# A change to a kernel

A Trainium2 kernel in raw Bass. Each change is traced through the code before it is run; then its result is given, and at the end why.

## The inputs

From the reference program:

~~~python
D_MODEL = 1024
BATCH = 1
SEQ = 256
DEPTH = 2
N_A_LAYERS = DEPTH // 2
N_B_LAYERS = DEPTH - N_A_LAYERS
PLE_DIM = 256
SSM_DIM = D_MODEL
SSM_GROUP_DIM = 16
SSM_GROUPS = SSM_DIM // SSM_GROUP_DIM
SSM_STATE = 64
SSM_CHUNK = 128
N_HEADS = 8
HEAD_DIM = 64
Q_BLOCK = 128
REL_BUCKETS = 32
REL_MAX_EXACT = REL_BUCKETS // 2
REL_MAX_DIST = 128
D_FF = 2816
CONV_WIDTH = 3
NEG_INF = -1e30
EPS = 1e-6
A_HEADS = 8
A_KV_HEADS = 2
A_WIDTH = A_HEADS * HEAD_DIM
A_KV_WIDTH = A_KV_HEADS * HEAD_DIM
IDX_HEADS = 4
IDX_DIM = 64
IDX_SCALE = (IDX_HEADS * IDX_DIM) ** -0.5
TOPK_MAX = 256
POOL_WINDOWS = (2, 4, 8, 16)
POOL_GROUP = 128
POOL_WIDTH = POOL_GROUP * len(POOL_WINDOWS)
EVEN_MIX_WIDTH = A_WIDTH + POOL_WIDTH
EVEN_IN_COLS = A_WIDTH + 2 * A_KV_WIDTH + IDX_HEADS * IDX_DIM + IDX_DIM + IDX_HEADS + POOL_WIDTH
C_HEADS = 16
C_WIDTH = C_HEADS * HEAD_DIM
D_FF_2 = -(-8 * D_MODEL // (3 * 256)) * 256
N_EVEN = (DEPTH + 1) // 2
N_ODD = DEPTH // 2
def setup_inputs(seed=0):
    out = dict(first_inputs(seed))
    for name, value in second_inputs(seed + 1).items():
        if name != "x":
            out[name + "_2"] = value
    return out
def setup_inputs(seed=0):
    import zlib
    import numpy as np
    out = dict(_drawn_inputs(seed))
    spreads = {}
    factors = {'ssm_norm': 3.835,
     'ssm_lambda_re': 8.0,
     'lambda_q1': 3.418,
     'lambda_k1': 4.62,
     'lambda_q2': 2.94,
     'lambda_k2': 4.326,
     'ple_norm': 3.691,
     'ev_q_norm_g_2': 8.0,
     'ev_k_norm_g_2': 8.0}
    for name, (base, spread) in spreads.items():
        noise = np.random.default_rng([zlib.crc32(name.encode()), seed]).standard_normal(out[name].shape)
        drawn = base * np.exp(spread * noise) if base else spread * noise
        out[name] = __import__('jax').numpy.asarray(drawn.astype(out[name].dtype))
    for name, factor in factors.items():
        out[name] = (out[name] * factor).astype(out[name].dtype)
    return out
~~~

## The kernel

This version passes the check below. Parts that the changes do not touch are left out, as marked.

~~~python
import math
from contextlib import ExitStack
import numpy as np
import concourse.bass as bass
from concourse import mybir
P = 128
D = 1024
T = 256
KT = D // P
TT = T // P
FF = 2816
STEPS = FF // (2 * P)
GROUPS, GDIM, STATE = 64, 16, 64
PAIRS = GROUPS // 2
# ... lines 15 to 20 left out
ROUND = 1.5 * 2.0 ** 23
LAM_INIT = 0.8 - 0.6 * math.exp(-0.3)
TWO_PI = 6.2831850
RING = 6
SPLIT = 3
QUARTERS = 4
STAGES = [("w_in", 4), ("glu", 8), ("ffn0", 3 * STEPS), ("ple0", 5), ("kvq", 12), ("wo", 4),
          ("ffn1", 3 * STEPS), ("ple1", 5), ("evin", 7), ("evout", 4), ("ffn2", 3 * STEPS),
          ("qkv", 12), ("out", 4), ("ffn3", 3 * STEPS)]
START, BANK, N_SLOTS, _u = {}, {}, 0, 0
for _name, _n in STAGES:
    START[_name], BANK[_name] = N_SLOTS, _u
# ... lines 33 to 49 left out
class Count:
    def __init__(self, sem):
        self.sem, self.n, self.i, self.per = sem, 0, None, 0
    def value(self):
        return self.n if self.i is None else self.i * self.per + self.n
    def enter(self, i, per):
        self.i, self.per, self.base = i, per, self.n
    def leave(self, turns):
        assert self.n - self.base == self.per, (self.n - self.base, self.per)
        self.n, self.i = self.base + self.per * turns, None
class Counts:
    def __init__(self, eng, sems):
        self.eng, self.sems, self.c = eng, sems, {}
    def of(self, name):
        if name not in self.c:
            self.c[name] = Count(self.sems(name))
        return self.c[name]
    def up(self, ins, name):
        c = self.of(name)
        c.n += 1
        ins.then_inc(c.sem, 1)
    def up_and_wait(self, ins, name):
        self.up(ins, name)
        self.eng.wait_ge(self.of(name).sem, self.of(name).value())
    def tell(self, name):
        c = self.of(name)
        c.n += 1
        self.eng.sem_inc(c.sem, 1)
    def wait(self, name, k=1):
        c = self.of(name)
        c.n += k
        self.eng.wait_ge(c.sem, c.value())
    def enter(self, i, **per):
        for name, k in per.items():
            self.of(name).enter(i, k)
        self.looped = list(per)
    def leave(self, turns):
        for name in self.looped:
            self.of(name).leave(turns)
def program(nc, a, out):
# ... lines 90 to 92 left out
    with ctx:
        def sb(name, shape, dt=f32):
            return ctx.enter_context(nc.sbuf_tensor(name, shape, dt))
        ring = sb("ring", [P, RING, 2048])
        with nc.sbuf_tensor("s5_work", [P, 2, SPLIT, 2048], f32) as s5_work:
# ... lines 98 to 106 left out
        with nc.sbuf_tensor("mix_r", [P, MIX], f32r) as mix_r:
            pass
        mix = sb("mix", [P, MIX])
        with nc.sbuf_tensor("s5_cm", [P, 2, 2, PAIRS, 32], f32) as s5_cm:
# ... lines 111 to 113 left out
        up = [ctx.enter_context(nc.psum_tensor(f"up{i}", [P, 2, T], f32)) for i in range(2)]
# ... lines 115 to 124 left out
        def sem(name):
            if name not in sems:
                sems[name] = ctx.enter_context(nc.semaphore(name))
            return sems[name]
        ring_full = [sem(f"ring_full{i}") for i in range(RING)]
        DMAS = ["par", "x", "s5_par", "s5_mat", "s5_c", "s5_t", "pe0", "pe1", "bias_oh", "bias_w",
                "bias_r", "halves", "causal", "stickmask", "outd"]
        dma = {n: sem(f"dma_{n}") for n in DMAS}
# ... lines 133 to 136 left out
                v = mix[:, at:at + n]
                if len(shape) == 2:
                    v = v.rearrange("p (a b) -> p a b", a=shape[0])
                if len(shape) == 3:
                    v = v.rearrange("p (a b c) -> p a b c", a=shape[0], b=shape[1])
                views.append(v)
                at += n
            assert at <= MIX, at
            return views
        (s_cs, s_sn, s_in, s_k0, s_y, s_tmat, s_prep, s_small, s_r) = carve(
            (PAIRS, P), (PAIRS, P), (2, 2, KT * P), (KT, P), (2, T), (P,), (3, PAIRS), (20, PAIRS), (4, P))
        def batches(v):
            return v.rearrange("p (n k a t) -> p n k a t", n=2, k=2, t=P)
        s_z, s_m = batches(s5_work[:, 0, 2]), batches(s5_work[:, 1, 2])
# ... lines 151 to 160 stand in the diff
            return v.rearrange("p (m i q) -> p m i q", m=4, i=2)
        (f_u, f_c, f_gg, f_h, f_pe) = carve((4, 258), (4, T), (2, T), (2, T), (4, T))
        gate_ps, val_ps, h_ps = side[:, 0, 0:T], side[:, 1, 0:T], side[:, 1, T:2 * T]
        (d_k, d_q, d_v, d_bias, d_tmp, d_sq, d_l, d_a, d_at, d_st, d_half) = carve(
            (KT, T), (KT, T), (TT, D), (HEADS, T), (3, 2 * T), (2, 2 * T), (2, 2 * T), (2, T),
            (2, 2 * T), (64,), (P,))
        at = KT * T * 2 + TT * D + HEADS * T + 12 * T + 8 * T + 64 + P
        d_sq_r = mix_r[:, at:at + 4 * T].rearrange("p (a b) -> p a b", a=2)
        d_half_r = mix_r[:, at + 4 * T:at + 4 * T + P]
        assert at + 4 * T + P <= MIX
        d_row = d_a.rearrange("p a b -> p (a b)")[0:HEADS, 0:384]
        d_oh = mix[0:33, 0:384 + HEADS]
        (e_v, e_k, e_q, e_pl, e_tmp, e_sq, e_l, e_a, e_at, e_mask, e_causal, e_w, e_rel, e_st, e_m8,
         e_out, e_cnt, e_pw, e_half, e_u, e_pa) = carve(
# ... lines 175 to 184 left out
        def by_parity(v):
            return v.rearrange("p (j s) -> p s j", s=2)
        def hi(name):
            return opnd[SET[name]][:, 0]
        def lo(name):
            return opnd[SET[name]][:, 1]
        block = ctx.enter_context(nc.Block())
        @block.sync
        def _(sp):
            def load(r, slot):
                sp.dma_start(ring[:, r], a["stream"][slot].rearrange("a p n -> (a p) n")).then_inc(ring_full[r], 16)
            sp.dma_start(par[:], a["par"]).then_inc(dma["par"], 16)
            sp.dma_start(x[:], a["x"]).then_inc(dma["x"], 16)
            for s in range(RING - 1):
# ... lines 199 to 204 stand in the diff
                    sp.wait_ge(sem("w_ready"), i * RING + (r + 1))
                    load(r, bass.ds(i * RING + (RING + r), 1))
            for s in range(RING * (turns + 1), N_SLOTS):
                sp.wait_ge(sem("w_ready"), s - RING + 1)
                load(s % RING, slice(s, s + 1))
            c = Counts(sp, sem)
            for m in range(KT):
                c.wait("x_ready", 8 * 9 + 1 if m == 0 else 1)
                sp.dma_start(out[m], x[:, m]).then_inc(dma["outd"], 16)
            sp.wait_ge(dma["outd"], 16 * KT)
        @block.gpsimd
        def _(pool):
            c = Counts(pool, sem)
            def low_part(s, k=0):
                c.wait("w_hi_ready")
                r, b = (s + k) % RING, (s + k) % SPLIT
                for q in range(QUARTERS):
                    cols = slice(q * 2048 // QUARTERS, (q + 1) * 2048 // QUARTERS)
# ... lines 223 to 228 stand in the diff
                z, m = s_z[:, n % 2], s_m[:, n % 2]
                c.wait("s5_prod", 2)
                if n:
                    c.wait("s5_p", 3)
                c.up(nc.gpsimd.tensor_tensor(z[:, 0], z[:, 0], m[:, 1], ALU.add), "s5_sum")
                c.up(nc.gpsimd.tensor_tensor(z[:, 1], m[:, 0], z[:, 1], ALU.subtract), "s5_sum")
            first = START["glu"] + 2
            c.wait("w_hi_ready", first)
            c.wait("w_ready", first)
            low_part(first)
            def low_parts(first, end):
                turns = (end - first) // RING
                with pool.Fori(0, turns) as i:
                    c.enter(i, w_hi_ready=RING, w_ready=RING)
                    for k in range(RING):
                        low_part(first, k)
                    c.leave(turns)
                for s in range(first + turns * RING, end):
                    low_part(s)
            low_parts(START["glu"] + SPLIT, START["evout"] + SPLIT)
            c.wait("pool_in", 2)
            src, dst = e_u, e_pb
            for g in range(4):
                wdt = 2 ** g
                c.up_and_wait(nc.gpsimd.tensor_tensor(dst[:, g:, 16:], src[:, g:, 16:], src[:, g:, 16 - wdt:16 + T - wdt],
                                                      ALU.add), "pool_step")
                src, dst = dst, e_pa if g % 2 == 0 else e_pb
# ... lines 256 to 259 left out
            pool.wait_ge(sem("pool_step"), c.of("pool_step").value())
            c.up(nc.gpsimd.tensor_tensor(e_cnt, e_cnt, e_u[:, :, 16:], ALU.subtract), "pooled")
            low_parts(START["evout"] + SPLIT, N_SLOTS)
        @block.scalar
        def _(act):
# ... lines 265 to 267 left out
            def high_part(s, i=None):
# ... lines 269 to 272 left out
                c.up(A(w_hi[:, s % SPLIT], ring[:, s % RING], ACT.Copy), "w_hi_ready")
            def high_parts_to(s):
                while ahead[0] <= min(s, N_SLOTS - 1):
                    high_part(ahead[0])
                    ahead[0] += 1
            def new_operand(name, squares=True):
                for m in range(KT):
                    if squares:
                        c.up(A(sq[:, m], x[:, m], ACT.Square), "sq_ready")
                    c.up(A(hi(name)[:, m], x[:, m], ACT.Copy, scale=gain(name, m)), "hi_ready")
            def from_psum(name, m, src, buf, scale=1.0):
                b = buf[:, m % 2]
                if m >= 2:
                    act.wait_ge(sem("lo_ready"), KT * UNIT[name] + m - 1)
                c.up_and_wait(A(b, src, ACT.Copy, scale=scale), "act_step")
                c.up(A(hi(name)[:, m], b, ACT.Copy), "hi_ready")
            def rms(tokens=False):
                nc.scalar.preload_act_table_set("natural_log_exp_and_others")
                c.wait("ssq")
                c.up_and_wait(A(rstd[:], aux[1][:, 0:T], ACT.Ln, scale=1.0 / D, bias=eps), "act_step")
                c.up(A(rstd[:], rstd[:], ACT.Exp, scale=-0.5), "rstd")
                if tokens:
# ... lines 295 to 303 stand in the diff
            c.wait("s5_mu")
            c.up(A(w[:, 8], w[:, 1], ACT.Exp), "mag")
            c.up(A(batch_order(w[:, 9]), pair_order(w[:, 1]), ACT.Exp, scale=2.0), "mag")
            c.wait("s5_turn")
            c.up(A(w[:, 6], w[:, 4], ACT.Sin, scale=TWO_PI), "s5_sc")
# ... lines 309 to 314 stand in the diff
            for m in range(KT):
                c.up(A(sq[:, m], x[:, m], ACT.Square), "sq_ready")
            high_parts_to(2)
# ... lines 318 to 329 stand in the diff
                c.up_and_wait(A(s_cs[:, q], s_sn[:, q], ACT.Sin, scale=TWO_PI / 2), "s5_sin")
                c.up(A(s_sn[:, q], s_sn[:, q], ACT.Sin, scale=TWO_PI), "s5_sin")
                c.up_and_wait(A(s_cs[:, q], s_cs[:, q], ACT.Square), "s5_sin")
                c.up(A(s_cs[:, q], s_cs[:, q], ACT.Copy, scale=-2.0, bias=1.0), "s5_tables")
            def decay(n):
                if n:
                    c.wait("s5_scan", 2)
# ... lines 337 to 342 stand in the diff
            c.wait("k0_ps")
            act.wait_ge(sem("s5_zero"), 2)
# ... lines 345 to 354 stand in the diff
                c.up_and_wait(A(b, b, ACT.Gelu_apprx_tanh), "act_step")
                c.up(A(hi("s5")[:, m], b, ACT.Copy), "hi_ready")
            for n in range(KT):
                decay(n)
                if n >= 3 and n % 2:
                    s5_act(n - 3)
                    s5_act(n - 2)
# ... lines 362 to 370 stand in the diff
                c.up(A(hi(name)[:, m], x[:, m], ACT.Copy, scale=gain(name, m)), "hi_ready")
            for m in range(KT):
                s = START["glu"] + m
                high_parts_to(s + 2)
                act.wait_ge(sem("mm_done"), s + 1)
                c.up(A(f_gg[:, 0], up[m % 2][:, 1], ACT.Sigmoid), "gated")
                if m == KT - 1:
                    high_parts_to(s + 3)
                operand_tile("ffn0", m)
            def ffn(l, end):
                S = START[f"ffn{l}"]
                def tile(parity, part):
                    c.wait("g_ready")
                    c.up(A(f_gg[:, 0], gate_ps, ACT.Gelu_apprx_tanh if l < 2 else ACT.Silu), "gated")
                    c.wait("h_raw")
                    c.up(A(opnd[1][:, 0, 2 * parity + part], h_ps, ACT.Copy), "h_hi")
                def slot(k, i=None):
                    if i is None:
                        high_parts_to(S + k + 3)
                    else:
                        high_part(S + k + 3, i)
                    j, part = (0, k) if k < 2 else ((k + 1) // 3, (k - 2) % 3)
                    if part != 2:
                        tile(j % 2, part)
                high_parts_to(S + 2)
# ... lines 396 to 398 left out
                turns = 4 if end else 3
                with act.Fori(0, turns) as i:
# ... lines 401 to 403 left out
                    c.leave(turns)
                ahead[0] = S + 11 + 6 * turns
                for k in range(8 + 6 * turns, 32):
                    slot(k)
                if end:
                    high_parts_to(S + 34)
                    for m in range(KT):
                        operand_tile(end, m)
            def pe_operand(l):
                act.wait_ge(dma[f"pe{l}"], 16)
                for k in range(2):
                    c.up(A(opnd[1][:, 0, 6 + k], f_pe[:, k], ACT.Copy), "pe_hi")
            def ple(l, ends):
                S = START[f"ple{l}"]
                high_parts_to(S + 3)
                rms()
                for g in range(4):
# ... lines 421 to 423 left out
                    high_parts_to(S + g + 4)
# ... lines 425 to 428 left out
            def residual(name, S):
                for m in range(KT):
                    high_parts_to(S + m // 2 + (3 if m >= 6 else 2))
                    operand_tile(name, m)
            def head_norms(n, count, raw, sqb, sq_r, first, banks):
                if n < count:
# ... lines 435 to 437 left out
                    c.up_and_wait(A(sqb[:, n % 2], raw[:, n % 3], ACT.Square), "act_step")
                    if n:
                        act.wait_ge(sem("hn_ssq"), first + n)
                    c.up(A(sq_r[:, 0], sqb[:, n % 2], ACT.Copy), "hn_sq")
                if 1 <= n <= count:
# ... lines 443 to 446 left out
                    c.up_and_wait(A(b, banks[(n - 1) % 2], ACT.Ln, scale=1.0 / HD, bias=eps), "hn_ln")
                    c.up(A(b, b, ACT.Exp, scale=-0.5), "hn_rstd")
# ... lines 449 to 456 left out
            def attn_copy(n, at, per):
                nk = n % 2 + 1
                c.wait("at_ps")
                src = up[n % 2][:].rearrange("p a t -> p (a t)").rearrange("p (j k q) -> p j k q", j=per, k=4 // per)
                for j in range(per):
                    t = (n // 2) % 2
                    dst = at[:, per * t + j].rearrange("p (k q) -> p k q", k=2)[:, 0:nk, (n % 2) * P:(n % 2) * P + P]
                    c.up(A(dst, src[:, j, 0:nk], ACT.Copy), "at_sb")
# ... lines 465 to 469 left out
            high_parts_to(S + 2)
            c.wait("mix_free")
            act.dma_start(d_oh, a["bias_oh"]).then_inc(dma["bias_oh"], 16)
            act.dma_start(d_half, a["halves"]).then_inc(dma["halves"], 16)
            rms(True)
            high_parts_to(S + 3)
            c.wait("bias_sb")
            act.dma_start(a["scratch"], d_row.unsqueeze(1).broadcast_to([HEADS, P, 384])).then_inc(dma["bias_w"], 16)
            act.wait_ge(dma["halves"], 16)
            c.up(A(d_half_r, d_half, ACT.Copy), "half_r")
            for n in range(8):
                high_parts_to(S + 4 + n + 2)
# ... lines 482 to 485 left out
            high_parts_to(S + 14)
            for n in range(2 * HEADS + 10):
                if n % 2 and 7 <= n < 2 * HEADS + 7:
                    h = (n - 7) // 2
                    c.wait("pv")
                    c.up(A(sq[:, h], aux[h % 2][:, 0:T], ACT.Copy), "o_raw")
                    c.up(A(d_q[:, h], aux[h % 2][:, 0:T], ACT.Square), "o_sq")
                if n % 2 and 9 <= n < 2 * HEADS + 9:
                    h = (n - 9) // 2
                    c.wait("o_ssq")
                    c.up_and_wait(A(d_q[:, h], aux[h % 2][:, T:2 * T], ACT.Ln, scale=1.0 / P, bias=eps), "o_ln")
                    c.up(A(d_q[:, h], d_q[:, h], ACT.Exp, scale=-0.5), "o_rstd")
                if n % 2 and n >= 11:
                    c.wait("o_norm")
                    c.up(A(hi("diff")[:, (n - 11) // 2], sq[:, (n - 11) // 2], ACT.Copy, scale=sub_g), "hi_ready")
# ... lines 501 to 512 left out
            high_parts_to(S + 2)
            c.wait("mix_free")
            act.dma_start(e_half, a["halves"]).then_inc(dma["halves"], 16)
# ... lines 516 to 520 left out
            for n in range(3 + 1):
                high_parts_to(S + (3, 5, 6, 8)[n])
# ... lines 523 to 526 left out
                if n == 0:
                    act.wait_ge(dma["halves"], 32)
                    c.up(A(e_half_r, e_half, ACT.Copy), "half_r")
                head_norms(n, 3, e_tmp, e_sq, e_sq_r, 8, [aux[0], aux[1]])
            high_parts_to(S + 9)
# ... lines 532 to 546 left out
            high_parts_to(S + 2)
# ... lines 548 to 551 left out
            for s in range(S, S + 12):
                high_parts_to(s + 2)
            high_parts_to(S + 14)
            for n in range(STICKS + 5):
                if n < STICKS:
                    c.wait("z_abs")
                    t = k_t[:, n % 2]
                    c.up_and_wait(A(t, t, ACT.Exp, scale=-1.0), "act_step")
# ... lines 560 to 573 left out
        def _(dve):
            c = Counts(dve, sem)
            V = nc.vector
            def step(ins):
                c.up_and_wait(ins, "dve_step")
            def low_tile(name, m, squares=True):
                c.wait("hi_ready")
                c.up(V.scalar_tensor_tensor(lo(name)[:, m], x[:, m], gain(name, m), hi(name)[:, m].bitcast(f32),
                                            ALU.mult, ALU.subtract), "lo_ready")
                if squares:
                    add_square(m)
            def low_of(name, m, buf):
                c.wait("hi_ready")
                c.up(V.tensor_tensor(lo(name)[:, m], buf[:, m % 2], hi(name)[:, m].bitcast(f32), ALU.subtract),
                     "lo_ready")
            def add_square(m):
                c.wait("sq_ready")
                if m > 1:
                    dve.wait_ge(sem("sq_sum"), c.of("sq_sum").value())
                if m:
                    c.up(V.tensor_tensor(sq[:, 0], sq[:, 0], sq[:, m], ALU.add), "sq_sum")
            def over_rms(dst, u):
                c.up_and_wait(V.tensor_tensor(dst, up[u][:], rstd[:].unsqueeze(1).broadcast_to([P, 2, T]), ALU.mult),
# ... lines 597 to 600 left out
            TTo, STT = V.tensor_tensor, V.scalar_tensor_tensor
# ... lines 602 to 605 left out
            c.up_and_wait(TTo(w[:, 1], lr, w[:, 0], ALU.mult), "s5_mu")
            also(TTo(w[:, 2], li, w[:, 0], ALU.mult))
            step(TTo(w[:, 17], lr, lr, ALU.mult))
            also(V.tensor_scalar(w[:, 2], w[:, 2], 1.0 / (2.0 * math.pi), None, ALU.mult))
            step(TTo(w[:, 18], li, li, ALU.mult))
            also(V.tensor_scalar(w[:, 3], w[:, 2], ROUND, -ROUND, ALU.add, ALU.add))
            step(TTo(w[:, 17], w[:, 17], w[:, 18], ALU.add))
            step(TTo(w[:, 4], w[:, 2], w[:, 3], ALU.subtract))
            c.tell("s5_turn")
            also(V.tensor_scalar(w[:, 2], w[:, 4], 2.0, None, ALU.mult))
            step(V.reciprocal(w[:, 17], w[:, 17]))
            step(V.tensor_scalar(w[:, 3], w[:, 2], ROUND, -ROUND, ALU.add, ALU.add))
            step(TTo(batch_order(w[:, 5]), pair_order(w[:, 2]), pair_order(w[:, 3]), ALU.subtract))
            dve.wait_ge(dma["par"], 16)
            step(TTo(tok[:, 0:2], pcol("lam")[:, 0:2], pcol("lam")[:, 2:4], ALU.mult))
            c.up(V.tensor_scalar(sub_g, pcol("subln"), 1.0 - LAM_INIT, None, ALU.mult), "lam_prod")
            def w_low(s):
                c.wait("w_hi_ready")
                c.up(TTo(w_lo[:, s % SPLIT], ring[:, s % RING], w_hi[:, s % SPLIT].bitcast(f32), ALU.subtract), "w_ready")
            def evacuate(s):
                dve.wait_ge(sem("mm_done"), START["w_in"] + s + 1)
                dst = sq[:, 2 * s:2 * s + 2].rearrange("p a (s j) -> p a s j", s=2)
                src = up[s % 2][:].rearrange("p a (j s) -> p a s j", s=2)
# ... lines 629 to 639 stand in the diff
            w_low(0)
            c.wait("mag", 2)
            c.wait("s5_sc", 2)
            step(TTo(w[:, 16], w[:, 7], w[:, 7], ALU.mult))
            also(V.tensor_scalar(w[:, 16], w[:, 16], -2.0, 1.0, ALU.mult, ALU.add))
            step(TTo(w[:, 11], w[:, 6], w[:, 8], ALU.mult))
            also(TTo(w[:, 10], w[:, 16], w[:, 8], ALU.mult))
            step(TTo(w[:, 19], w[:, 11], li, ALU.mult))
            also(STT(w[:, 18], w[:, 10], -1.0, lr, ALU.add, ALU.mult))
            step(TTo(w[:, 2], w[:, 11], lr, ALU.mult))
            also(TTo(w[:, 18], w[:, 18], w[:, 19], ALU.add))
            step(STT(w[:, 3], w[:, 10], -1.0, li, ALU.add, ALU.mult))
            also(TTo(w[:, 12], w[:, 18], w[:, 17], ALU.mult))
            step(TTo(w[:, 2], w[:, 2], w[:, 3], ALU.subtract))
            also(TTo(w[:, 18], w[:, 12], w[:, 10], ALU.mult))
            step(TTo(w[:, 13], w[:, 2], w[:, 17], ALU.mult))
            also(TTo(w[:, 2], w[:, 12], w[:, 11], ALU.mult))
            also(TTo(w[:, 19], w[:, 13], w[:, 11], ALU.mult))
            step(TTo(w[:, 3], w[:, 13], w[:, 10], ALU.mult))
            also(TTo(w[:, 14], w[:, 18], w[:, 19], ALU.subtract))
            step(TTo(w[:, 15], w[:, 2], w[:, 3], ALU.add))
            c.wait("sq_ready", KT)
            for h in (4, 2, 1):
# ... lines 663 to 689 stand in the diff
                return table[:, 4 * n:4 * n + 4].unsqueeze(1).broadcast_to([P, 2, 4, P])
            def s5_products(n):
                if n % 2 == 0:
                    c.wait("s5_tables")
                c.wait("s5_bu")
                if n >= 2:
                    dve.wait_ge(sem("s5_p"), 3 * (n - 1))
                b = n % 2
                bu = acc[:, 2 * b:2 * b + 2].rearrange("p e (i k t) -> p k (e i) t", i=2, k=2)
                cs, sn = (both(t, n) for t in (s_cs, s_sn))
                c.up(TTo(s_z[:, b], cs, bu, ALU.mult), "s5_prod")
                c.up(TTo(s_m[:, b], sn, bu, ALU.mult), "s5_prod")
            def s5_scan(n):
                c.wait("s5_sum", 2)
                c.wait("s5_r")
                for k in range(2):
                    z = flat(s_z[:, n % 2, k])
                    ins = V.tensor_tensor_scan(z, flat(s_r), z, 0.0, ALU.mult, ALU.add)
                    c.up(ins, "s5_scan")
                dve.wait_ge(sem("s5_scan"), 2 * n + 2)
            def s5_back(n):
                if n >= 2:
                    c.wait("s5_y")
                b = n % 2
                z, sn = s_z[:, b], s_sn[:, 4 * n:4 * n + 4]
                c.up(TTo(s_pc[:, b], both(s_cs, n), z, ALU.mult), "s5_p")
                c.up(STT(s_ps[:, b, 0], z[:, 0], -1.0, sn, ALU.mult, ALU.mult), "s5_p")
                c.up(TTo(s_ps[:, b, 1], z[:, 1], sn, ALU.mult), "s5_p")
            def y_bank(m):
                return up[m % 2][:, 0] if m % 4 < 2 else side[:, m % 2, 0:T]
            def s5_output(m):
                dve.wait_ge(sem("s5_y"), 2 * (m // 2) + 2)
                if m >= 2:
                    dve.wait_ge(sem("lo_ready"), KT + m - 1)
                c.up(STT(by_parity(s_y[:, m % 2]), sq[:, m].rearrange("p (s j) -> p s j", s=2), pcol("dskip", m, 1),
                         y_bank(m).rearrange("p (s j) -> p s j", s=2), ALU.mult, ALU.add), "s5_ysum")
            def s5_low(m):
                c.wait("hi_ready")
                c.up(TTo(lo("s5")[:, m], s_y[:, m % 2], hi("s5")[:, m].bitcast(f32), ALU.subtract), "lo_ready")
# ... lines 729 to 741 left out
            w_low(START["glu"] + 1)
# ... lines 743 to 746 left out
            for m in range(KT):
                c.wait("gated")
                step(V.tensor_tensor(f_h[:, 0], up[m % 2][:, 0], f_gg[:, 0], ALU.mult))
                c.tell("up_free")
                c.up_and_wait(V.tensor_tensor(x[:, m], x[:, m], f_h[:, 0], ALU.add), "x_ready")
# ... lines 752 to 754 left out
            def ffn(l, end):
# ... lines 756 to 761 left out
                def tile(s, k, u, i, n, parity, part):
                    dve.wait_ge(sem("mm_done"), s + k + 1 if i is None else i * 6 + (s + k + 1))
                    if conv:
                        over_rms(f_u[:, 0:2, 2:258], u)
                        for t, o in ((0, gate_ps), (1, val_ps)):
# ... lines 767 to 773 left out
                            step(V.tensor_scalar(o, f_u[:, t, 2:258], w4[2], w4[3], ALU.mult, ALU.add))
                            step(V.scalar_tensor_tensor(o, f_u[:, t, 1:257], w4[1], o, ALU.mult, ALU.add))
                            ins = V.scalar_tensor_tensor(o, f_u[:, t, 0:256], w4[0], o, ALU.mult, ALU.add)
                            if t == 0:
                                c.up_and_wait(ins, "g_ready")
                            else:
                                step(ins)
                    else:
                        over_rms(side[:, :, 0:T], u)
                        c.tell("g_ready")
                    c.wait("gated")
                    c.up_and_wait(V.tensor_tensor(h_ps, f_gg[:, 0], val_ps, ALU.mult), "h_raw")
                    hh, hl = opnd[1][:, 0, 2 * parity + part], opnd[1][:, 1, 2 * parity + part]
                    c.wait("h_hi")
                    c.up_and_wait(V.tensor_tensor(hl, h_ps, hh.bitcast(f32), ALU.subtract), "h_ready")
                up0 = BANK[f"ffn{l}"]
                for j in range(3):
                    for part in range(2):
                        s = S + part if j == 0 else S + 3 * j - 1 + part
                        tile(s, 0, (up0 + part) % 2, None, 2 * j + part, j % 2, part)
                with dve.Fori(0, 4) as i:
                    c.enter(i, **(dict(dve_step=20, up_free=4, g_ready=4, gated=4, h_raw=4, h_hi=4, h_ready=4) if conv
                                  else dict(up_free=4, g_ready=4, gated=4, h_raw=4, h_hi=4, h_ready=4)))
                    for j in (3, 4):
                        for part in range(2):
                            tile(S + 8, 3 * (j - 3) + part, (up0 + part) % 2, i, 2 * j + part, j % 2, part)
                    c.leave(4)
                for m in range(KT):
                    if m % 2 == 0:
                        c.wait("acc_bank") if m < KT - 2 else dve.wait_ge(sem("mm_done"), S + 33)
                    c.up_and_wait(V.tensor_tensor(x[:, m], x[:, m], acc[:, m // 2, (m % 2) * T:(m % 2) * T + T],
                                                  ALU.add), "x_ready")
# ... lines 806 to 809 left out
            def pe_operand():
                for k in range(2):
                    c.wait("pe_hi")
                    c.up(V.tensor_tensor(opnd[1][:, 1, 6 + k], f_pe[:, k], opnd[1][:, 0, 6 + k].bitcast(f32),
                                         ALU.subtract), "pe_ready")
            def ple(l, ends):
# ... lines 816 to 818 left out
                for g in range(4):
# ... lines 820 to 822 left out
                    c.tell("ple_u")
# ... lines 824 to 826 left out
                    for e in range(2):
                        m = 2 * g + e
                        c.up_and_wait(V.tensor_tensor(x[:, m], x[:, m], f_c[:, b + e], ALU.add), "x_ready")
# ... lines 830 to 832 left out
                c.tell("mix_free")
# ... lines 834 to 836 left out
            def residual(name, S, u0):
                for g in range(4):
                    dve.wait_ge(sem("mm_done"), S + g + 1)
                    for e in range(2):
                        m = 2 * g + e
                        c.up_and_wait(V.tensor_tensor(x[:, m], x[:, m], up[(u0 + g) % 2][:, e], ALU.add), "x_ready")
                        if m:
                            low_tile(name, m - 1)
                    c.tell("up_free")
# ... lines 846 to 850 left out
            def head_raw(n, s, u, tmp):
                dve.wait_ge(sem("mm_done"), s + 1)
                over_rms(tmp[:, n % 3].rearrange("p (a t) -> p a t", a=2), u)
                c.tell("hn_raw")
            def head_low(n, sqb, sq_r):
                c.wait("hn_sq")
                c.up(V.tensor_tensor(sq_r[:, 1], sqb[:, n % 2], sq_r[:, 0].bitcast(f32), ALU.subtract), "hn_lo")
            def softmax_head(n, lbuf, st, bias):
# ... lines 859 to 863 left out
                c.up_and_wait(V.scalar_tensor_tensor(L, S2, HD ** -0.5, bias.unsqueeze(1).broadcast_to([P, 2, nk]),
                                                     ALU.mult, ALU.add), "scores_read")
                c.up(V.tensor_reduce(st[:, 40 + 2 * b:42 + 2 * b], L, AX.X, ALU.max, negate=True), "neg_max")
            def softmax_tail(n, lbuf, abuf, st, diff):
# ... lines 868 to 875 left out
                if diff:
                    step(V.tensor_scalar(L[:, 1], L[:, 1], r[:, 1:2], neg_lam, ALU.mult, ALU.mult))
                    c.up(V.scalar_tensor_tensor(abuf[:, b, 0:nk], L[:, 0], r[:, 0:1], L[:, 1], ALU.mult, ALU.add),
# ... lines 879 to 883 left out
                dve.wait_ge(sem("probs"), c.of("probs").value())
# ... lines 885 to 889 left out
            for g in range(4):
                values(S + g, (u0 + g) % 2, d_v[:, :, g * 256:(g + 1) * 256], 256)
                c.tell("up_free")
# ... lines 893 to 896 left out
            def diff_normed(n):
                c.wait("hn_rstd")
                dst = (d_k if n % 2 == 0 else d_q)[:, 2 * (n // 2):2 * (n // 2) + 2]
                c.up_and_wait(V.scalar_tensor_tensor(dst, d_tmp[:, n % 3].rearrange("p (a t) -> p a t", a=2),
# ... lines 901 to 911 left out
            for n in range(2 * HEADS + 10):
# ... lines 913 to 925 left out
                if n % 2 and n >= 11:
# ... lines 927 to 929 left out
                    c.up(V.scalar_tensor_tensor(lo("diff")[:, h], sq[:, h], sub_g, hi("diff")[:, h].bitcast(f32),
                                                ALU.mult, ALU.subtract), "lo_ready")
# ... lines 932 to 943 left out
            c.tell("up_free")
            c.wait("rstd")
            def even_normed(n):
                c.wait("hn_rstd")
                src = e_tmp[:, n % 3].rearrange("p (a t) -> p a t", a=2)
                bc = e_sq[:, n % 2].rearrange("p (a t) -> p a t", a=2)
                if n == 0:
                    c.up_and_wait(V.scalar_tensor_tensor(e_k, src[:, 0], pcol("evqk", 0, 1), bc[:, 0],
                                                         ALU.mult, ALU.mult), "qk_ready")
                else:
                    c.up_and_wait(V.scalar_tensor_tensor(e_q[:, 2 * n - 2:2 * n], src, pcol("evqk", 1, 1), bc,
                                                         ALU.mult, ALU.mult), "qk_ready")
            def pooled_slot(g):
                dve.wait_ge(sem("mm_done"), S + 6 + g)
                over_rms(e_u[:, 2 * g:2 * g + 2, 16:], (u0 + 5 + g) % 2)
                c.tell("pool_in")
            e_relu = e_at.rearrange("p a b -> p (a b)").rearrange("p (q h k) -> p q h k", q=2, h=4)
            def index(qb, between):
# ... lines 962 to 964 left out
                for h in range(4):
                    step(V.scalar_tensor_tensor(sc, e_relu[:, qb, h, 0:nk], e_w[:, qb, h:h + 1],
                                                sc if h else e_causal[:, qb, 0:nk], ALU.mult, ALU.add))
# ... lines 968 to 975 left out
                step(V.tensor_tensor(sc, sc, e_causal[:, qb, 0:nk], ALU.add))
# ... lines 977 to 987 left out
            c.tell("idx_ready")
# ... lines 989 to 1006 left out
            c.tell("mix_free")
            S, u0 = START["qkv"], BANK["qkv"]
            c.wait("rstd_tok")
            for g in range(4):
                values(S + g, (u0 + g) % 2, k_v[:, :, g * 256:(g + 1) * 256], 256)
                c.tell("up_free")
            c.wait("rstd")
            for n in range(8):
# ... lines 1015 to 1017 left out
                c.tell("stick_qk")
            dve.wait_ge(dma["stickmask"], 32)
            for n in range(STICKS + 3):
                if n < STICKS:
# ... lines 1022 to 1024 left out
                    c.up(V.scalar_tensor_tensor(k_z[:, n % 6], acc[:, n % 2, 0:384], HD ** -0.5, k_mask,
                                                ALU.mult, ALU.add), "z_sb")
                if n >= 3:
                    h = n - 3
                    c.wait("remain")
                    c.up(V.tensor_tensor(k_z[:, h % 6], k_z[:, h % 6], acc[:, 2 + h % 2, 0:384], ALU.subtract),
# ... lines 1031 to 1035 left out
                if 1 <= n <= STICKS:
                    c.wait("log1p")
                    h = n - 1
                    c.up(V.scalar_tensor_tensor(k_b[:, h % 2], k_z[:, h % 6], 0.0, k_t[:, h % 2], ALU.max, ALU.add),
# ... lines 1040 to 1047 left out
        def _(pe):
# ... lines 1049 to 1051 left out
            def slot_ready(s, i=None):
                pe.wait_ge(sem("w_ready"), s + 1 if i is None else i * 6 + (s + 1))
# ... lines 1054 to 1063 left out
            def up_slot(name, s, i=None, fresh=False, tiles=2):
# ... lines 1065 to 1067 left out
                for k in range(KT):
# ... lines 1069 to 1071 left out
                    for m in range(tiles):
                        w = slice((2 * k + m) * P, (2 * k + m + 1) * P)
# ... lines 1074 to 1079 left out
            def slot_part(name, s, o, ks):
                b = s % SPLIT
                for k in ks:
                    c.wait("hi_ready")
                    c.wait("lo_ready")
                    for m in range(2):
                        w = slice((2 * k + m) * P, (2 * k + m + 1) * P)
# ... lines 1087 to 1090 left out
            def token_slot(name, s, fresh=False):
# ... lines 1092 to 1094 left out
                for k in range(KT):
# ... lines 1096 to 1098 left out
                    for t in range(TT):
                        w = slice(2 * k * P, (2 * k + 2) * P)
                        q = slice(t * P, (t + 1) * P)
# ... lines 1102 to 1104 left out
            def down_slot(s, ops, first, last, i=None, each=False, added=None):
                slot_ready(s, i)
                b = s % SPLIT
                for m in range(KT):
                    if added is not None and m % 2 == 0:
                        pe.wait_ge(sem("x_ready"), added + m + 2)
                    for k in range(2):
                        w = slice((8 * k + m) * P, (8 * k + m + 1) * P)
# ... lines 1113 to 1124 left out
                c.up(ins, "ssq")
            pe.wait_ge(dma["par"], 16)
            c.wait("lam_prod")
            c.up(MM(aux[1][:, 0:2], ones, tok[:, 0:2], start=True, stop=True), "lam_sum")
            S = START["w_in"]
            up_slot("ssm", S, fresh=True)
            pe.wait_ge(dma["s5_mat"], 16)
            for r in range(2):
                for m in range(KT):
                    o = acc[:, 2 * r + m // 4, (m % 4) * P:(m % 4) * P + P]
                    ins = nc.tensor.transpose(o, s_in[:, 1, r, m * P:(m + 1) * P], ident)
                c.up(ins, "s5_bt_ps")
            c.wait("lam_exp")
            rms(adds=3)
# ... lines 1139 to 1151 stand in the diff
                        ins = MM(side[32 * q:32 * q + 32, 0, 32 * m:32 * m + 32], s_bt[:, r, 4 * m + q],
                                 s5_cm[:, r, 0, 4 * m + q], start=(r == 0), stop=(r == 1),
                                 tile_position=(0, 32 * q), skip_group_check=True)
            c.up(ins, "k0_ps")
            def s5_in(n):
                M, b = n // 2, n % 2
                if b == 0:
                    c.wait("up_free")
                if n >= 2:
                    c.wait("s5_prod", 2)
                for s in range(2):
                    for i in range(2):
                        for r in range(2):
                            for e in range(2):
                                q, m = 2 * b + e, 2 * M + i
                                rows = slice(32 * q, 32 * q + 32)
                                at = (2 * i + r) * P
                                ins = MM(acc[:, q, at:at + P], s_in[rows, s, r, m * P:(m + 1) * P],
# ... lines 1170 to 1172 left out
            def s5_out(n):
# ... lines 1174 to 1183 left out
                for i in range(2):
                    for k, v in enumerate((s_pc[:, n % 2, 0], s_pc[:, n % 2, 1], s_ps[:, n % 2, 1],
                                           s_ps[:, n % 2, 0])):
                        for odd in range(2):
                            for e in range(2):
                                q = 2 * b + e
                                pair, cols = 4 * (2 * M + i) + q, slice(32 * q, 32 * q + 32)
                                o = bank(i)[cols, P:T] if odd else bank(i)[cols, 1:P]
                                rhs = v[:, 2 * e + i] if odd else v[:, 2 * e + i, 0:P - 1]
                                ins = MM(o, s5_cm[:, k % 2, 1 - odd, pair], rhs, start=False, stop=(k == 3),
                                         tile_position=(0, 32 * q), skip_group_check=True)
                c.up(ins, "s5_y")
            c.wait("s5_ab_sb", 2)
            s5_in(0)
            s5_in(1)
            c.wait("k0_sb", 4)
            pe.wait_ge(sem("up_free"), 4)
            for n in range(KT):
# ... lines 1202 to 1208 stand in the diff
                    slot_part("s5", START["glu"], o, range(4))
                s5_out(n)
            S = START["glu"]
            slot_part("s5", S, o, range(4, KT))
            for m in range(1, KT):
                up_slot("s5", S + m)
            def ffn(l, name):
                S = START[f"ffn{l}"]
                assert used[0] == BANK[f"ffn{l}"]
                up_slot(name, S, fresh=True)
                rms()
                up_slot(name, S + 1)
                up_slot(name, S + 2)
                up_slot(name, S + 3)
# ... lines 1223 to 1285 left out
            def diff_scores(n):
# ... lines 1287 to 1289 left out
                for e in range(2):
                    r = slice(HD * e, HD * e + HD)
# ... lines 1292 to 1345 left out
            def index_scores(qb):
                c.wait("idx_relu" if qb else "idx_ready")
                for h in range(4):
                    r = slice(HD * (h % 2), HD * (h % 2) + HD)
# ... lines 1350 to 1365 left out
            def even_scores(n):
# ... lines 1367 to 1369 left out
                for e in range(2):
                    r = slice(HD * e, HD * e + HD)
# ... lines 1372 to 1419 left out
            for n in range(STICKS + 4):
                for h in ((0, 1) if n == 0 else (n + 1,)):
                    if h < STICKS:
                        m, r = h // 2, slice(HD * (h % 2), HD * (h % 2) + HD)
# ... lines 1424 to 1456 left out
def _up(*cols):
    w = np.concatenate(cols, axis=1)
# ... lines 1459 to 1472 left out
def _stream(i):
    s = [_up(c) for c in _pieces(i["ssm_w_in"][0])]
    glu = i["ssm_w_glu"][0]
    s += [_up(glu[:, m * P:(m + 1) * P], glu[:, D + m * P:D + (m + 1) * P]) for m in range(KT)]
# ... lines 1477 to 1514 left out
def _layout(i):
# ... lines 1516 to 1534 left out
    pairs = lambda v: v.reshape(PAIRS, P).T
    dt = np.repeat(i["ssm_log_dt"][0][:, None], STATE, axis=1)
    a["s5_par"] = np.stack([pairs(i["ssm_lambda_re"][0]), pairs(i["ssm_lambda_im"][0]), pairs(dt)], axis=1)
    b = np.zeros((4, 32, 2, KT, P), f)
    cc = np.zeros((P, 2, PAIRS, 32), f)
# ... lines 1540 to 1545 left out
    a["s5_b"], a["s5_c"] = b.reshape(P, 2, KT, P), cc
    a["tmat"] = np.broadcast_to(np.arange(P, dtype=f), (P, P))
# ... lines 1548 to 1552 left out
    a["count"] = np.broadcast_to(cnt, (P, 4, T))
    a["halves"] = np.kron(np.eye(2), np.ones((HD, HD))).astype(f)
# ... lines 1555 to 1573 left out
~~~

## The check

Each version is built for the chip and then run in the instruction-level simulator with its race detector on. The run must end, and the outputs must be finite and agree with the reference within bounds. A version can fail by a data race, a semaphore race, a deadlock, NaN or inf, wrong values, a read of memory that it has not written, or a refusal by the build. The simulator fills memory that was never written with NaN and refuses most reads of bytes that still belong to an earlier tile.

## Change 1, to the kernel above

~~~diff
--- before.py
+++ after.py
@@ -151,10 +151,14 @@
         s_pc, s_ps = batches(s5_work[:, 0, 0]), batches(s5_work[:, 1, 0])
         def flat(v):
             return v.rearrange("p a b -> p (a b)")
-        def halves(v):
-            return v.rearrange("p (k a b) -> p k a b", k=2, b=32)
-        s_craw, s_t0, s_t1 = halves(flat(s_cs)[:, 0:2048]), halves(flat(s_cs)[:, 2048:4096]), halves(flat(s_sn)[:, 0:2048])
-        s_bt, s_ab = halves(ring[:, 5]), halves(ring[:, 0])
+        def halves(v, n=32):
+            return v.rearrange("p (k a b) -> p k a b", k=2, b=n)
+        s_craw, s_cn = halves(flat(s_cs)[:, 2048:4096]), halves(flat(s_sn)[:, 2048:3072], GDIM)
+        s_t0, s_t1 = halves(flat(s_sn)[:, 3072:4096], GDIM), halves(ring[:, 0, 0:1024], GDIM)
+        s_bt, s_bn = halves(ring[:, 5]), halves(ring[:, 0, 1024:2048], GDIM)
+        s_ab = s_in[:, 0].rearrange("p k (a b) -> p k a b", b=32)
+        def own(v, h):
+            return v[STATE * h:STATE * h + STATE], slice(GDIM * h, GDIM * h + GDIM)
         def batch_order(v):
             return v.rearrange("p (m q i) -> p m i q", m=4, i=2)
         def pair_order(v):
@@ -199,6 +203,7 @@
                 load(s, slice(s, s + 1))
             sp.wait_ge(sem("k0_ps"), 1)
             load(RING - 1, slice(RING - 1, RING))
+            sp.wait_ge(sem("s5_cm"), 8)
             turns = N_SLOTS // RING - 1
             with sp.Fori(0, turns) as i:
                 for r in range(RING):
@@ -223,6 +228,8 @@
                     ins = nc.gpsimd.tensor_tensor(w_lo[:, b, cols], ring[:, r, cols], w_hi[:, b, cols].bitcast(f32),
                                                   ALU.subtract)
                 c.up(ins, "w_ready")
+            c.up(nc.gpsimd.memset(s5_cm[:], 0.0), "s5_clear")
+            c.up(nc.gpsimd.memset(s_ab, 0.0), "s5_clear")
             c.up(nc.gpsimd.memset(s_k0, 0.0), "s5_zero")
             c.up(nc.gpsimd.memset(s_r[:, :, 0:1], 0.0), "s5_zero")
             for n in range(KT):
@@ -295,9 +302,7 @@
                     c.up_and_wait(A(tok[:, 2:4], aux[0][:, 0:2], ACT.Ln, scale=1.0 / D, bias=eps), "act_step")
                     c.up(A(tok[:, 2:4], tok[:, 2:4], ACT.Exp, scale=-0.5), "rstd_tok")
             act.dma_start(s_prep, a["s5_par"]).then_inc(dma["s5_par"], 16)
-            act.dma_start(s_in[:, 1], a["s5_b"].rearrange("p r m t -> p r (m t)")).then_inc(dma["s5_mat"], 16)
             act.dma_start(s_tmat, a["tmat"]).then_inc(dma["s5_t"], 16)
-            act.dma_start(s_craw, a["s5_c"]).then_inc(dma["s5_c"], 16)
             act.wait_ge(dma["s5_par"], 16)
             w = s_small
             c.up(A(w[:, 0], s_prep[:, 2], ACT.Exp), "dt")
@@ -309,6 +314,8 @@
             c.up(A(w[:, 7], w[:, 4], ACT.Sin, scale=TWO_PI / 2), "s5_sc")
             act.wait_ge(dma["par"], 16)
             act.wait_ge(dma["x"], 16)
+            act.dma_start(s_in[:, 1], a["s5_b"].rearrange("p r m t -> p r (m t)")).then_inc(dma["s5_mat"], 16)
+            act.dma_start(s_craw, a["s5_c"]).then_inc(dma["s5_c"], 16)
             for m in range(KT):
                 c.up(A(hi("ssm")[:, m], x[:, m], ACT.Copy, scale=gain("ssm", m)), "hi_ready")
             high_parts_to(0)
@@ -318,12 +325,21 @@
             for r in range(2):
                 c.wait("s5_bt_ps")
                 src = acc[:, 2 * r:2 * r + 2].rearrange("p a (b c) -> p (a b) c", c=32)
+                if r == 0:
+                    act.wait_ge(sem("w_ready"), 1)
+                for h in range(2):
+                    part, cols = own(src, h)
+                    c.up(A(own(s_bn, h)[0][:, r], part[:, :, cols], ACT.Copy, scale=1.0 - 2.0 * r), "s5_bn")
                 c.up(A(s_bt[:, r], src, ACT.Copy, scale=1.0 - 2.0 * r), "s5_bt")
             c.wait("lam_sum")
             c.up(A(lam_e, aux[1][:, 0:2], ACT.Exp), "lam_exp")
             c.wait("eps")
             rms()
             high_parts_to(3)
+            act.wait_ge(dma["s5_c"], 16)
+            for h in range(2):
+                part, cols = own(s_craw, h)
+                c.up(A(own(s_cn, h)[0], part[:, :, :, cols], ACT.Copy), "s5_cn")
             def s5_tables(g):
                 q = slice(8 * g, 8 * g + 8)
                 c.wait("s5_frac")
@@ -337,6 +353,8 @@
                 src = w[:, 9, 4 * n:4 * n + 4].unsqueeze(2).broadcast_to([P, 4, P - 1])
                 c.up(A(s_r[:, :, 1:P], src, ACT.Copy), "s5_r")
             s5_tables(0)
+            s5_tables(1)
+            high_parts_to(START["glu"])
             for r in range(2):
                 c.wait("s5_ab_ps")
                 c.up(A(s_in[:, 0, r], acc[:, 2 * r:2 * r + 2].rearrange("p a b -> p (a b)"), ACT.Copy), "s5_ab_sb")
@@ -345,10 +363,8 @@
             for q in range(4):
                 r = slice(32 * q, 32 * q + 32)
                 c.up(A(s_k0[r, :, r], side[r, 0, 0:T].rearrange("p (m c) -> p m c", c=32), ACT.Copy), "k0_sb")
-            for g in range(1, 4):
-                s5_tables(g)
-                if g == 2:
-                    high_parts_to(START["glu"])
+            s5_tables(2)
+            s5_tables(3)
             def s5_act(m):
                 c.wait("s5_ysum")
                 b = s_y[:, m % 2]
@@ -362,9 +378,8 @@
             act.wait_ge(sem("s5_p"), 3 * KT)
             high_parts_to(START["glu"] + 1)
             s5_act(KT - 2)
-            act.wait_ge(sem("s5_y"), KT)
+            s5_act(KT - 1)
             high_parts_to(START["glu"] + 2)
-            s5_act(KT - 1)
             def operand_tile(name, m):
                 c.wait("x_ready")
                 c.up(A(sq[:, m], x[:, m], ACT.Square), "sq_ready")
@@ -629,11 +644,22 @@
                 r = by_parity(rstd[:]).unsqueeze(1).broadcast_to([P, 2, 2, P])
                 c.up_and_wait(TTo(dst, src, r, ALU.mult), "up_free")
             def complex_product(dst0, dst1, src, f0, f1, op0, op1, name):
-                g0, g1 = (w[:, f].unsqueeze(1).unsqueeze(3).broadcast_to([P, 2, PAIRS, 32]) for f in (f0, f1))
+                g0, g1 = (w[:, f].unsqueeze(1).unsqueeze(3).broadcast_to([P, 2, PAIRS, GDIM]) for f in (f0, f1))
                 also(TTo(s_t0, src, g0, ALU.mult))
                 step(TTo(s_t1, src, g1, ALU.mult))
-                c.up(TTo(dst0, s_t0[:, 0], s_t1[:, 1], op0), name)
-                c.up_and_wait(TTo(dst1, s_t1[:, 0], s_t0[:, 1], op1), name)
+                for h in range(2):
+                    t0, t1 = own(s_t0, h)[0], own(s_t1, h)[0]
+                    (d0, cols), (d1, _) = own(dst0, h), own(dst1, h)
+                    c.up(TTo(d0[:, :, cols], t0[:, 0], t1[:, 1], op0), name)
+                    c.up(TTo(d1[:, :, cols], t1[:, 0], t0[:, 1], op1), name)
+                dve.wait_ge(sem(name), c.of(name).value())
+            def turns(g):
+                q = slice(8 * g, 8 * g + 8)
+                step(TTo(s_cs[:, q], s_tmat.unsqueeze(1).broadcast_to([P, 8, P]),
+                         w[:, 5, q].unsqueeze(2).broadcast_to([P, 8, P]), ALU.mult))
+                step(V.tensor_scalar(s_sn[:, q], s_cs[:, q], ROUND, -ROUND, ALU.add, ALU.add))
+                step(TTo(s_sn[:, q], s_cs[:, q], s_sn[:, q], ALU.subtract))
+                c.tell("s5_frac")
             dve.wait_ge(dma["x"], 16)
             for m in range(KT):
                 low_tile("ssm", m, squares=False)
@@ -663,27 +689,25 @@
                 c.up_and_wait(TTo(sq[:, 0:h], sq[:, 0:h], sq[:, h:2 * h], ALU.add), "sq_sum")
             w_low(1)
             w_low(2)
-            dve.wait_ge(dma["s5_c"], 16)
-            c.wait("s5_bt", 2)
-            complex_product(s_ab[:, 0], s_ab[:, 1], s_bt, 10, 11, ALU.add, ALU.subtract, "s5_ab")
+            dve.wait_ge(dma["s5_t"], 16)
+            turns(0)
+            turns(1)
+            c.wait("s5_clear", 2)
+            c.wait("s5_bn", 4)
+            complex_product(s_ab[:, 0], s_ab[:, 1], s_bn, 10, 11, ALU.add, ALU.subtract, "s5_ab")
             c.wait("lam_exp")
             step(TTo(neg_lam, little[:, 4:5], little[:, 3:4], ALU.subtract))
             step(V.tensor_scalar(neg_lam, neg_lam, -LAM_INIT, None, ALU.add))
             c.wait("rstd")
             evacuate(0)
             w_low(3)
-            complex_product(s5_cm[:, 0, 0], s5_cm[:, 1, 0], s_craw, 12, 13, ALU.subtract, ALU.add, "s5_cm")
+            c.wait("s5_cn", 2)
+            complex_product(s5_cm[:, 0, 0], s5_cm[:, 1, 0], s_cn, 12, 13, ALU.subtract, ALU.add, "s5_cm")
             evacuate(1)
-            complex_product(s5_cm[:, 0, 1], s5_cm[:, 1, 1], s_craw, 14, 15, ALU.subtract, ALU.add, "s5_cm")
+            complex_product(s5_cm[:, 0, 1], s5_cm[:, 1, 1], s_cn, 14, 15, ALU.subtract, ALU.add, "s5_cm")
             evacuate(2)
-            dve.wait_ge(dma["s5_t"], 16)
-            for g in range(4):
-                q = slice(8 * g, 8 * g + 8)
-                step(TTo(s_cs[:, q], s_tmat.unsqueeze(1).broadcast_to([P, 8, P]),
-                         w[:, 5, q].unsqueeze(2).broadcast_to([P, 8, P]), ALU.mult))
-                step(V.tensor_scalar(s_sn[:, q], s_cs[:, q], ROUND, -ROUND, ALU.add, ALU.add))
-                step(TTo(s_sn[:, q], s_cs[:, q], s_sn[:, q], ALU.subtract))
-                c.tell("s5_frac")
+            turns(2)
+            turns(3)
             w_low(START["glu"])
             evacuate(3)
             def both(table, n):
@@ -1139,13 +1163,14 @@
             up_slot("ssm", S + 1)
             up_slot("ssm", S + 2)
             up_slot("ssm", S + 3)
-            c.wait("s5_ab", 2)
+            c.wait("s5_ab", 4)
+            c.wait("s5_bt", 2)
             for r in range(2):
                 for m in range(KT):
                     o = acc[:, 2 * r + m // 4, (m % 4) * P:(m % 4) * P + P]
                     ins = nc.tensor.transpose(o, s_ab[:, r, 4 * m:4 * m + 4].rearrange("p a b -> p (a b)"), ident)
                 c.up(ins, "s5_ab_ps")
-            c.wait("s5_cm", 2)
+            c.wait("s5_cm", 4)
             for m in range(KT):
                 for r in range(2):
                     for q in range(4):
@@ -1202,7 +1227,7 @@
                 if n + 2 < KT:
                     s5_in(n + 2)
                 if n == 0:
-                    c.wait("s5_cm", 2)
+                    c.wait("s5_cm", 4)
                 if n == KT - 1:
                     c.wait("s5_ysum", 2)
                     o = begin_slot(START["glu"])
~~~

### Trace

1. Hunks in order.
 - Views: `s_craw` moves to `s_cs` 2048:4096, `s_cn` takes `s_sn` 2048:3072, `s_t0` takes `s_sn` 3072:4096. `s_t1` and `s_bn` are the two halves of `ring[:, 0]`, and `s_ab` is `s_in[:, 0]`. `own` picks 64 partitions and 16 columns.
 - SP: adds a wait for `s5_cm` at 8 before the reload loop.
 - Pool: two memsets, `s5_clear`.
 - ACT: two DMAs move later. `s5_bn` and `s5_cn` copies are added, tables 1 and `high_parts_to(glu)` come earlier, and the `s5_y` wait goes.
 - DVE: compact `complex_product`, `turns`, and new waits.
 - PE: waits `s5_ab` 4, `s5_bt` 2, `s5_cm` 4 and 4.

2. Shapes. A half of ring row 0 has 1024 floats = 2*32*16, which fits `halves(..., GDIM)`. `s_in` is (2, 2, 1024), so `s_ab` is [P, 2, 32, 32]. For h=1, `own` gives partitions 64:128 and columns 16:32. In `TTo(d0[:, :, cols], t0[:, 0], t1[:, 1], op0)` all three operands are [64, 32, 16] and both SBUF inputs start at partition 64h. The Trainium skill's Vector page describes a hang when two inputs start in different quadrants; here they start in the same one. The first products have g0 broadcast to [P, 2, 32, 16], matching `s_bn` and `s_t0`. All are legal.

3. Are the compact blocks the whole data? `pairs` reshapes to (PAIRS, P).T, so partition p is 64*(group%2)+state, and the 32 columns are two groups of 16. `own` matches that. The fill of `b` and `cc` is left out (lines 1540 to 1545); both begin as zeros, and group structure gives nonzeros only on each group's own block. The off blocks of `s_ab` and `s5_cm` come from `memset(s_ab, 0.0)` and `memset(s5_cm[:], 0.0)`, before `c.wait("s5_clear", 2)` on DVE. Both memsets precede every product, so no byte stays unwritten when PE reads it.

4. Can the memset of `s5_cm` strike a neighbour that shares its bytes? The allocation after its `with` is left out. The old code wrote `s5_cm` right after `evacuate(0)`, while PE still reads the `ssm` operand, and PE reads it while `s5_act` writes the `s5` operand, so neither operand shares it. Work on pool's memset starts at time zero; no other early writer of that area is printed. No conflict shows.

5. Ring row 0. Stream slot 0 is read by ACT (`w_hi_ready` 1) and DVE `w_low(0)` (`w_ready` 1). ACT then does `act.wait_ge(sem("w_ready"), 1)` before the first `s5_bn` write. DVE writes `s_t1` only after `c.wait("s5_bn", 4)`, itself after its own `w_low(0)` finished. Reload of row 0 (slot 6): the SP passes `k0_ps`, then `s5_cm` >= 8, then `w_ready` >= 1. Two products of 2 halves * 2 results give exactly 8 increments. The last reads of `s_t1` are the instructions carrying those increments, and `s_bn` was read earlier. No reload overwrites live data.

6. Does the SP wait for 8 close a cycle? Second `s5_cm` product needs `evacuate(1)`, which needs `mm_done` 2, that is stream slots 0 and 1, and `w_low(3)`, slot 3. Slots 0 to 4 load at once. Nothing there needs slot 6. No cycle.

7. `s5_bn` count: r=0,1 times h=0,1 is 4. ACT reads `acc` banks 0-1 after the first `s5_bt_ps`, while PE transposes into banks 2-3. Later PE overwrites `acc` with the `s_ab` transposes: `c.wait("s5_ab", 4)` carries the `s5_bn` reads and `c.wait("s5_bt", 2)` carries the `s5_bt` reads. The second wait also orders `s_bt` before the k0 matmuls, replacing the DVE wait that went. Closed.

8. `s_in[:, 0]` is both transpose source and result. ACT writes `s_in[:, 0, r]` after the r-th `s5_ab_ps`. At r=0 PE may still read `s_ab[:, 1]`, which is `s_in[:, 0, 1]`, disjoint from `s_in[:, 0, 0]`. PE then waits `s5_ab_sb` 2 before `s5_in`. Closed.

9. Table overlap. `turns(0)` and `turns(1)` write rows 0:16 = floats 0:2048 of `s_cs` and `s_sn`; `s_craw`, `s_cn` and `s_t0` start at 2048 or above. `turns(2)` writes 2048:3072 in both, over `s_craw` and `s_cn`. ACT read `s_craw` before `s5_cn` 2, awaited by DVE. The `s_cn` reads finish in step waits within both products. `turns(3)` writes 3072:4096: `s_t0` in `s_sn` was last read before `dve.wait_ge(sem(name), c.of(name).value())`, and the upper part of `s_craw` is covered by `s5_cn`. ACT copies `s_craw` after `act.wait_ge(dma["s5_c"], 16)`. `turns` itself has `s5_t` 16 and a finished `w[:, 5]`.

10. Inside `complex_product`, does the second call overwrite `s_t0` early? The closing wait is at 4 for `s5_ab`, 4 and then 8 for `s5_cm`. The four results write disjoint blocks, so they need no order among themselves. PE's first wait at `s5_cm` 4 cannot be met by the second product, since DVE issues it only after 4 arrived.

11. Deadlock between ACT and DVE. ACT: `s5_bn`, `lam_exp`, rms, high parts to 3, `s5_cn`, tables 0 and 1, high part 4, then `s5_ab_ps`. DVE: `w_low(1)`, `w_low(2)`, turns 0-1 (`s5_frac` 2), `s5_ab`, rstd, evacuate(0), `w_low(3)`, `s5_cn`, first cm, evacuate(1), second cm, evacuate(2), turns 2-3, `w_low(4)`, evacuate(3). Tables 0 and 1 need only `s5_frac` 2, told before DVE's wait on ACT. High part 4 reuses split slot 1; its guard is left out, but slot 1 frees with `mm_done` 2, which PE reaches without anything later from ACT. PE's slot 3 needs `w_ready` 4 and evacuate(1), both ahead of `s5_ab_ps`. Tables 2 and 3 come after k0, and `s5_frac` 3 and 4 do not depend on ACT past high part 3. No cycle.

12. The removed `act.wait_ge(sem("s5_y"), KT)`: `high_parts_to(glu + 2)` writes slot 6 % 3 = 0, the bytes of `s_pc` if, as the sizes suggest, `s5_work` shares the split buffers. PE reads them in `s5_out(7)`. Now `s5_act(KT - 1)` comes first and waits the 8th `s5_ysum`; DVE's `s5_output(7)` waits `s5_y` >= 2*3+2 = 8. The order is carried through DVE. Pool's `low_part(6)` waits `w_hi_ready` 7, so it is later as well.

13. Does that swap block? `s5_ysum` 8 needs `s5_out(7)`, and PE issues it after `slot_part` k 0..3, which needs operands 0..3, slot 4 and, by the wait before it, `s5_ysum` 6. High part 5 is already issued before `s5_act(6)`. DVE does not make low part 6; Pool does. Closed.

14. The moved DMAs write `s_in[:, 1]` and `s_craw`; PE waits `s5_mat` 16 and ACT waits `s5_c` 16. Each still has one DMA per semaphore, so 16 means landed, as the Trainium skill's DMA page states.

15. Weighing: no fault found. The riskiest access is the scratch in `ring[:, 0]`, closed by `sp.wait_ge(sem("s5_cm"), 8)` and `act.wait_ge(sem("w_ready"), 1)`. The remaining doubt is left-out lines: the bytes under `s5_cm` and the fill of `b` and `cc`. A pass is forecast.

Verdict before the run: it passes the check (chance of passing: 85 in 100).

### Result

The version passed the check. It also gave the right result on a Trainium2 chip.

## Why change 1 passed

A near version failed with a data race:

~~~text
RaceCondition: Single-core race (core 0)
WRITE(ring) without proper synchronization with prior op READ(ring) which is DVE instruction #73, but this WRITE is only synchronized with DVE instructions through #70. The current op is SDMA packets on HWDGE queue of SP (qSPDynamicHW) engines 0,1,2,3,4,5,6,7,8,9,10,11,12,13,14,15 (#8 on engine 0).
Prior Instruction I-2199 : DVE TensorTensor wait:S[dve_step]>=44 out=[dt.float32@s5_cm_set+1024:[[4096, 64], [32, 32], [1, 16]]] in=[dt.float32@mix_set+7168:[[15264, 64], [1, 512]], dt.float32@ring_set+512:[[12288, 64], [1, 512]]] op=AluOpType.subtract  update:S[s5_cm]++1
[cut]
~~~

From that version to this one:

~~~diff
--- before.py
+++ after.py
@@ -204,4 +204,5 @@
             sp.wait_ge(sem("k0_ps"), 1)
             load(RING - 1, slice(RING - 1, RING))
+            sp.wait_ge(sem("s5_cm"), 8)
             turns = N_SLOTS // RING - 1
             with sp.Fori(0, turns) as i:
~~~

The place most easily broken is the scratch in `ring[:, 0]`. `s_t1` lies there, and stream slot 6 is loaded into the same row by the first trip of the SP loop.

`sem("k0_ps")` does not cover it. PE raises `k0_ps` after `c.wait("s5_cm", 4)`, which is the first C product only. `w_ready` at 1 shows only that `w_low(0)` has read the row. The second C product writes and reads `s_t1` later.

Each product makes four increments, so `sp.wait_ge(sem("s5_cm"), 8)` holds the reload until the second product's last read of `s_t1`.

The near version lacks exactly that line. Its message names DVE #73: output `s5_cm_set+1024` is `s5_cm[:, 0, 1]`, rows 0 to 63, the first result of the second product. Its inputs are `mix_set+7168` (`s_t0[:, 0]`) and `ring_set+512` (`s_t1[:, 1]`). The SP write to `ring` is ordered with DVE only through #70; likely that is `evacuate(1)`, just before the two scratch products.

The message states the deciding rule: a write needs synchronization with the prior read. The new wait closes no cycle, since the second product needs nothing from slot 6.

The trace in hindsight. The forecast was right. Step 5 decided it, with the count 2*2*2 = 8, and step 6 showed that the wait cannot block.

Step 11 is false in "do not depend on ACT past high part 3". DVE reaches `turns(2)` only after `c.wait("s5_cn", 2)`, and ACT issues those copies after `high_parts_to(3)`. They still precede `s5_tables(0)`, so there is no cycle. "told before DVE's wait on ACT" in the same step holds only for the `s5_bn` wait and the waits after it; DVE has earlier waits on ACT, such as `c.wait("mag", 2)`.

Steps 4, 11 and 12 rested partly on left-out lines: the bytes shared with `s5_cm`, the split slot's guard, and the place of `s5_work`. Step 3 left the fill of `b` and `cc` open. The pass and the chip result show no harm from any of them.

To carry over. When scratch is placed in a ring slot that a DMA reloads, check that the reload waits for the last read of the scratch, counting the increments of every product that uses it, and that this last use needs nothing from the held load.
